# A change to a kernel

A Trainium2 kernel in Tile. Each change is traced through the code before it is run; then its result is given, and at the end why.

## The inputs

From the reference program:

~~~python
D_MODEL = 1024
BATCH = 1
SEQ = 1024
DEPTH = 2
GRID_W = 64
CTX_LEN = 256
EPS = 1e-6
LRU_WIDTH = D_MODEL
LRU_HEADS = 8
LRU_HEAD_DIM = LRU_WIDTH // LRU_HEADS
LRU_C = 8.0
CONV_W = 4
CONV_LEFT = 2
FNET_WIDTH = D_MODEL
FNET_GROUPS = 4
FNET_GROUP_DIM = FNET_WIDTH // FNET_GROUPS
EVEN_IN = 2 * (LRU_WIDTH + FNET_WIDTH)
EVEN_MIX = LRU_WIDTH + FNET_WIDTH
RET_HEADS = 4
RET_QK_DIM = D_MODEL // RET_HEADS
RET_V_DIM = 2 * D_MODEL // RET_HEADS
RET_QK = RET_HEADS * RET_QK_DIM
RET_MIX = RET_HEADS * RET_V_DIM
ODD_IN = 2 * RET_QK + 2 * RET_MIX
CHUNK = 128
ROPE_THETA = 10000.0
ROPE_FREQS = RET_QK_DIM // 4
kernel_name = 'hybrid_rglru_fourier_retention_prefix_trunk'
_drawn_inputs = setup_inputs
def setup_inputs(seed: int = 0):
    key = jax.random.key(seed)
    ks = jax.random.split(key, 21)
    n_even = (DEPTH + 1) // 2
    n_odd = DEPTH // 2
    f32 = jnp.float32
    def nrm(k, shape, scale):
        return scale * jax.random.normal(k, shape, f32)
    u = jax.random.uniform(ks[16], (n_even, 2, LRU_WIDTH), f32, 0.9, 0.999)
    a = u ** (1.0 / LRU_C)
    base_lg = jnp.log1p(-jnp.exp2(-5.0 - jnp.arange(RET_HEADS, dtype=f32)))
    return {
        'x': nrm(ks[0], (BATCH, SEQ, D_MODEL), 1.0),
        'c': nrm(ks[1], (BATCH, D_MODEL), 1.0),
        'ctx': nrm(ks[2], (BATCH, CTX_LEN, D_MODEL), 1.0),
        'c_ctx': nrm(ks[3], (D_MODEL,), 1.0),
        'mod_w': nrm(ks[4], (DEPTH, D_MODEL, 3 * D_MODEL), D_MODEL ** -0.5),
        'mod_b': nrm(ks[5], (DEPTH, 3 * D_MODEL), 0.01),
        'pre_g': 1.0 + nrm(ks[6], (DEPTH, D_MODEL), 0.02),
        'post_g': 1.0 + nrm(ks[7], (DEPTH, D_MODEL), 0.02),
        'mix_w_in': nrm(ks[8], (n_even, D_MODEL, EVEN_IN), D_MODEL ** -0.5),
        'mix_w_out': nrm(ks[9], (n_even, EVEN_MIX, D_MODEL), EVEN_MIX ** -0.5),
        'conv_w': nrm(ks[10], (n_even, CONV_W, LRU_WIDTH), CONV_W ** -0.5),
        'conv_b': nrm(ks[11], (n_even, LRU_WIDTH), 0.01),
        'lru_wa': nrm(ks[12], (n_even, 2, LRU_HEADS, LRU_HEAD_DIM, LRU_HEAD_DIM), LRU_HEAD_DIM ** -0.5),
        'lru_ba': nrm(ks[13], (n_even, 2, LRU_WIDTH), 0.01),
        'lru_wx': nrm(ks[14], (n_even, 2, LRU_HEADS, LRU_HEAD_DIM, LRU_HEAD_DIM), LRU_HEAD_DIM ** -0.5),
        'lru_bx': nrm(ks[15], (n_even, 2, LRU_WIDTH), 0.01),
        'lru_lam': jnp.log(a) - jnp.log1p(-a),
        'fnet_w': nrm(ks[17], (n_even, FNET_GROUPS, FNET_GROUP_DIM, FNET_GROUP_DIM), FNET_GROUP_DIM ** -0.5),
        'ret_w_in': nrm(ks[18], (n_odd, D_MODEL, ODD_IN), D_MODEL ** -0.5),
        'ret_w_out': nrm(ks[19], (n_odd, RET_MIX, D_MODEL), RET_MIX ** -0.5),
        'ret_log_gamma': base_lg * jnp.exp(nrm(ks[20], (n_odd, 2, RET_HEADS), 0.05)),
    }
def setup_inputs(seed=0):
    import zlib
    import numpy as np
    out = dict(_drawn_inputs(seed))
    spreads = {}
    factors = {'post_g': 2.754, 'conv_b': 4.414, 'lru_ba': 30.412, 'lru_bx': 8.0}
    for name, (base, spread) in spreads.items():
        noise = np.random.default_rng([zlib.crc32(name.encode()), seed]).standard_normal(out[name].shape)
        drawn = base * np.exp(spread * noise) if base else spread * noise
        out[name] = jnp.asarray(drawn.astype(out[name].dtype))
    for name, factor in factors.items():
        out[name] = (out[name] * factor).astype(out[name].dtype)
    return out
~~~

## The kernel

This version passes the check below. Parts that the changes do not touch are left out, as marked.

~~~python
from contextlib import ExitStack
import numpy as np
import concourse.bass as bass
import concourse.tile as tile
from concourse import mybir
F32 = mybir.dt.float32
F32R = mybir.dt.float32r
AF = mybir.ActivationFunctionType
ALU = mybir.AluOpType
AX = mybir.AxisListType
PSUM = bass.MemoryType.PSUM
DRAM = bass.MemoryType.DRAM
P = 128
D = 1024
T = 1024
TC = 256
NT = T + TC
KT = D // P
EPS = 1e-6
H = 4
NCH = T // P
CHUNKS = [(0, 256), (256, 512), (768, 512)]
def build(nc, tc, I, out, dbg=None):
    ctx = ExitStack()
    with ctx:
        _build(ctx, nc, tc, I, out, dbg or {})
def _build(ctx, nc, tc, I, out, dbg):
    def mm(o, a, b, start, stop):
        nc.tensor.matmul(o, lhsT=a, rhs=b, start=start, stop=stop)
    def low(o, x, h, eng=None):
        hh = h.bitcast(F32)
        if eng is nc.gpsimd:
            nc.gpsimd.tensor_tensor(out=o, in0=x, in1=hh, op=ALU.subtract)
        else:
            nc.vector.tensor_tensor(out=o, in0=x, in1=hh, op=ALU.subtract)
    def split(x, h, l, he="a", le="v"):
        if he == "a":
            nc.scalar.copy(h, x)
        else:
            nc.vector.tensor_copy(h, x)
        low(l, x, h, nc.gpsimd if le == "g" else None)
    def acc3(o, ah, al, bh, bl, start, stop):
        mm(o, ah, bh, start, False)
        mm(o, ah, bl, False, False)
        mm(o, al, bh, False, stop)
    def pool(name, bufs=1, side=None, space=None):
        kw = dict(name=name, bufs=bufs)
        if side:
            kw["side"] = side
        if space:
            kw["space"] = space
        if space is not DRAM:
            kw["reuse_waits"] = "tile"
        return tc.alloc_tile_pool(**kw)
    dram = pool("dram", space=DRAM)
    yb_d = dram.tile([KT, P, NT], F32, name="yb_d")
    x1_d = dram.tile([KT, P, T], F32, name="x1_d")
    qs_d = dram.tile([H, P, NCH, 384], F32, name="qs_d")
    k_d = dram.tile([H, 10, P, 256], F32, name="k_d")
    v_d = dram.tile([H, 10, P, 512], F32, name="v_d")
    g_d = dram.tile([H, P, NCH, 4, P], F32, name="g_d")
    cp = pool("const")
    ones = cp.tile([P, P], F32, name="ones")
    nc.vector.memset(ones, 1.0)
    eps_t = cp.tile([P, 1], F32, name="eps_t")
    nc.vector.memset(eps_t, EPS)
    ident = cp.tile([P, P], F32, name="ident")
    nc.scalar.dma_start(ident, I["ident"])
    sel = cp.tile([P, 2], F32, name="sel")
    nc.scalar.dma_start(sel, I["sel"])
    modb = cp.tile([P, 2, 24], F32, name="modb")
    nc.scalar.dma_start(modb, I["modb"])
    gcol = cp.tile([P, 2, 2, 8], F32, name="gcol")
    nc.scalar.dma_start(gcol, I["gcol"])
    convw = cp.tile([P, 5, 8], F32, name="convw")
    nc.scalar.dma_start(convw, I["convw"])
    lrub = cp.tile([P, 3, 2, 8], F32, name="lrub")
    nc.scalar.dma_start(lrub, I["lrub"])
    cc = cp.tile([P, 8, 2], F32, name="cc")
    nc.scalar.dma_start(cc, I["cc"])
    s32 = cp.tile([P, 8, 32], F32, name="s32")
    nc.vector.memset(s32, 0.0)
    nc.scalar.activation(s32[:, :, 0:2], cc, AF.Silu)
    gs = cp.tile([P, 2, 8, 2], F32, name="gs")
    sh = cp.tile([P, 2, 8, 2], F32, name="sh")
    gp = cp.tile([P, 2, 8, 2], F32, name="gp")
    sc1 = cp.tile([P, 2, 8], F32, name="sc1")
    nc.vector.tensor_scalar(out=sc1, in0=modb[:, :, 8:16], scalar1=1.0, scalar2=None, op0=ALU.add)
    sp8 = cp.tile([P, 2, 8], F32, name="sp8")
    sn8 = cp.tile([P, 2, 8], F32, name="sn8")
    def softplus():
        t = [cp.tile([P, 2, 8], F32, name=f"spt{i}") for i in range(5)]
        lam = lrub[:, 2]
        nc.vector.tensor_scalar(out=t[0], in0=lam, scalar1=-1.0, scalar2=None, op0=ALU.mult)
        nc.vector.tensor_tensor(out=t[1], in0=t[0], in1=lam, op=ALU.max)
        nc.scalar.activation(t[2], t[1], AF.Exp, scale=-1.0)
        nc.vector.tensor_scalar(out=t[3], in0=t[2], scalar1=2.0, scalar2=None, op0=ALU.add)
        nc.vector.reciprocal(t[1], t[3])
        nc.vector.tensor_tensor(out=t[2], in0=t[2], in1=t[1], op=ALU.mult)
        nc.vector.tensor_tensor(out=t[3], in0=t[2], in1=t[2], op=ALU.mult)
        nc.vector.tensor_scalar(out=t[4], in0=t[3], scalar1=1.0 / 19, scalar2=None, op0=ALU.mult)
        for n in (17, 15, 13, 11, 9, 7, 5, 3):
            nc.vector.scalar_tensor_tensor(out=t[4], in0=t[4], scalar=1.0 / n, in1=t[3], op0=ALU.add, op1=ALU.mult)
        nc.vector.scalar_tensor_tensor(out=t[4], in0=t[4], scalar=1.0, in1=t[2], op0=ALU.add, op1=ALU.mult)
        nc.vector.tensor_scalar(out=t[0], in0=t[0], scalar1=0.0, scalar2=None, op0=ALU.max)
        nc.vector.scalar_tensor_tensor(out=t[4], in0=t[4], scalar=2.0, in1=t[0], op0=ALU.mult, op1=ALU.add)
        nc.vector.tensor_scalar(out=sp8, in0=t[4], scalar1=8.0, scalar2=None, op0=ALU.mult)
        nc.vector.tensor_scalar(out=sn8, in0=t[4], scalar1=-8.0, scalar2=None, op0=ALU.mult)
    def mod_piece(pl, psl, src):
        raw = pl.tile([P, 8, 256], F32, tag="modw", name="modw")
        nc.sync.dma_start(raw, src)
        a = psl.tile([P, 512], F32, tag="aux", name="mod_a", bufs=4)
        for k in range(8):
            j = k % 4
            nc.tensor.matmul(a[32 * j:32 * j + 32, 0:256], lhsT=s32[:, k, :], rhs=raw[:, k, :],
                             start=(k < 4), stop=(k >= 4), tile_position=(0, 32 * j))
        r = pl.tile([P, 256], F32, tag="modr", name="modr")
        nc.vector.tensor_copy(r, a[:, 0:256])
        c4 = psl.tile([P, 512], F32, tag="aux", name="mod_c", bufs=4)
        for h in range(2):
            mm(c4[:, 2 * h:2 * h + 2], r[:, h * P:(h + 1) * P], sel, True, True)
        return c4
    def mod_pre(pl, psl, l, f):
        c4 = mod_piece(pl, psl, I["modA"][l, f])
        nc.vector.tensor_scalar(out=sh[:, l, f, :], in0=c4[:, 0:2], scalar1=modb[:, l, f:f + 1], scalar2=None, op0=ALU.add)
        nc.vector.tensor_scalar(out=gs[:, l, f, :], in0=c4[:, 2:4], scalar1=sc1[:, l, f:f + 1],
                                scalar2=gcol[:, 0, l, f:f + 1], op0=ALU.add, op1=ALU.mult)
    def mod_gate(pl, psl, l, i):
        c4 = mod_piece(pl, psl, I["modG"][l, i])
        for h in range(2):
            f = 2 * i + h
            nc.vector.tensor_scalar(out=gp[:, l, f, :], in0=c4[:, 2 * h:2 * h + 2], scalar1=modb[:, l, 16 + f:17 + f],
                                    scalar2=gcol[:, 1, l, f:f + 1], op0=ALU.add, op1=ALU.mult)
    def rstd_into(r, ss):
        nc.scalar.activation(r, ss, AF.Sqrt, bias=eps_t, scale=1.0 / D)
        nc.vector.reciprocal(r, r)
    xp = pool("xop")
    def xtile(k):
        return (xp.tile([P, NT], F32R, tag=f"xh{k}", name=f"xh{k}"), xp.tile([P, NT], F32R, tag=f"xl{k}", name=f"xl{k}"))
    wp = pool("w0", side="right")
    fc = pool("fconst")
    ps = pool("ps0", space=PSUM)
    def wtile(src, off=0):
        raw = wp.tile([P, 8, P], F32, tag="wr", name="wr", bufs=2)
        wh = wp.tile([P, 8, P], F32R, tag="wh", name="wh", bufs=2)
        wl = wp.tile([P, 8, P], F32R, tag="wl", name="wl", bufs=2)
        if off:
            with tc.high_priority(offset=off):
                nc.sync.dma_start(raw, src)
                split(raw, wh, wl)
        else:
            nc.sync.dma_start(raw, src)
            split(raw, wh, wl)
        return wh, wl
    hx = [None] * KT
    sp = pool("start")
    xr = []
    for f in range(KT):
        t = sp.tile([P, NT], F32, tag=f"xr{f}", name=f"xr{f}")
# ... lines 160 to 162 left out
    sst = [ps.tile([P, 512], F32, tag="mm", name="ss", bufs=4) for _ in CHUNKS]
    for f in range(KT):
        for i, (c0, cn) in enumerate(CHUNKS):
            sq = sp.tile([P, 512], F32, tag="sq", name="sq", bufs=3)
            nc.scalar.activation(sq[:, :cn], xr[f][:, c0:c0 + cn], AF.Square)
            mm(sst[i][:, :cn], ones, sq[:, :cn], f == 0, f == KT - 1)
    rs = sp.tile([P, NT], F32, name="rs")
    for i, (c0, cn) in enumerate(CHUNKS):
        rstd_into(rs[:, c0:c0 + cn], sst[i][:, :cn])
    for f in range(KT):
        mod_pre(sp, ps, 0, f)
        hx[f] = xtile(f)
        hh, hl = hx[f]
        for c0, cn in CHUNKS:
# ... lines 177 to 183 left out
    def proj0(n, off):
        wh, wl = wtile(I["win"][n], off)
        for c0, cn in CHUNKS:
            o = ps.tile([P, 512], F32, tag="mm", name="pj", bufs=4)
            for k in range(KT):
                hh, hl = hx[k]
                acc3(o[:, :cn], wh[:, k, :], wl[:, k, :], hh[:, c0:c0 + cn], hl[:, c0:c0 + cn], k == 0, k == KT - 1)
            yield c0, cn, o
    dft = {}
    cts = fc.tile([P, 260], F32, name="cts")
    nc.scalar.dma_start(cts, I["dftx"])
    cd = fc.tile([P, 2, 2, 256], F32, name="cd")
    nc.scalar.dma_start(cd, I["cd"])
    dh = fc.tile([P, 2, 1028], F32R, name="dh")
    dl = fc.tile([P, 2, 1028], F32R, name="dl")
    COSE, COSO, SINE, SINO = (0, 258), (258, 256), (514, 256), (770, 258)
    fp = pool("four")
    for j in range(2):
        for b in range(2):
            s = slice(b * 514, (b + 1) * 514)
            dr = fp.tile([P, 514], F32, tag="fw", name="dr", bufs=1)
            nc.scalar.dma_start(dr, I["dftc"][:, j, s])
            split(dr, dh[:, j, s], dl[:, j, s])
    for g in range(4):
        fw = fp.tile([P, 2, 256], F32, tag="fw", name="fw")
        nc.sync.dma_start(fw, I["fw"][g])
        cw = []
        for m in range(2):
            pc = ps.tile([P, 2, 256], F32, tag="aux", name="cwp", bufs=4)
# ... lines 213 to 215 left out
            f_ = fp.tile([P, 2, 256], F32, tag=f"cwf{m}", name=f"cwf{m}")
            h_ = fp.tile([P, 2, 256], F32R, tag=f"cwh{m}", name=f"cwh{m}")
            l_ = fp.tile([P, 2, 256], F32R, tag=f"cwl{m}", name=f"cwl{m}")
# ... lines 219 to 223 left out
        for ct in range(2):
            z = fp.tile([P, NT + 2], F32, tag="z", name="z", bufs=1)
# ... lines 226 to 230 left out
            s2 = fp.tile([P, 4], F32, tag="zsp", name="zsp", bufs=2)
            zz = []
            for e, op in ((0, ALU.add), (1, ALU.subtract)):
                w = fp.tile([P, 512], F32, tag=f"ze{e}", name=f"ze{e}", bufs=1)
                wc = fp.tile([P, P], F32, tag=f"zc{e}", name=f"zc{e}", bufs=2)
# ... lines 236 to 239 left out
                wh = fp.tile([P, 512], F32R, tag=f"zh{e}", name=f"zh{e}", bufs=2)
                wl = fp.tile([P, 512], F32R, tag=f"zl{e}", name=f"zl{e}", bufs=2)
# ... lines 242 to 247 left out
        A = {}
        Ac = []
        for e in range(2):
            f_, h_, l_ = cw[e]
            for par in range(2):
                pa = ps.tile([P, 2, 256], F32, tag="aux", name="pa", bufs=4)
# ... lines 254 to 258 left out
                ah = fp.tile([P, 2, 256], F32R, tag=f"ah{e}{par}", name="ah")
                al = fp.tile([P, 2, 256], F32R, tag=f"al{e}{par}", name="al")
                split(pa, ah, al)
                A[e, par] = (ah, al)
            pa = ps.tile([P, 2, 256], F32, tag="aux", name="pac", bufs=4)
            for ct in range(2):
                mm(pa[:, 0, :], zf[ct][e][0], f_[:, ct, :], ct == 0, ct == 1)
            a = fp.tile([P, 256], F32, tag=f"ac{e}", name="ac")
            nc.scalar.copy(a, pa[:, 0, :])
            Ac.append(a)
        for ct in range(2):
            cs = slice(ct * P, (ct + 1) * P)
            pn = ps.tile([P, 512], F32, tag="aux", name="pn", bufs=4)
            for k in range(2):
                mm(pn[:, 0:2], cw[0][0][:, k, cs], zsp[k][:, 0:2], k == 0, k == 1)
            nb = fp.tile([P, 4], F32, tag="nb", name="nb", bufs=2)
            nc.vector.tensor_copy(nb[:, 0:2], pn[:, 0:2])
            nc.vector.tensor_scalar(out=nb[:, 2:4], in0=pn[:, 0:2], scalar1=-1.0, scalar2=None, op0=ALU.mult)
            def dftmm(e, par, blk):
                o = ps.tile([P, 512], F32, tag="aux", name="pd", bufs=4)
                b0, bn = blk
                ah, al = A[e, par]
                for j in range(2):
                    acc3(o[:, :bn], ah[:, j, cs], al[:, j, cs], dh[:, j, b0:b0 + bn], dl[:, j, b0:b0 + bn], j == 0, j == 1)
                return o
            pe = dftmm(0, 0, COSE)
            po = dftmm(0, 1, COSO)
            spe = fp.tile([P, 258], F32, tag="spe", name="spe")
            nc.scalar.activation(spe[:, 0:258:2], pe[:, 0:258:2], AF.Identity, bias=nb[:, 0:1], scale=1.0)
            nc.scalar.activation(spe[:, 1:258:2], pe[:, 1:258:2], AF.Identity, bias=nb[:, 2:3], scale=1.0)
            u = fp.tile([P, 256], F32, tag="u", name="u")
# ... lines 290 to 294 left out
            sqe = fp.tile([P, 256], F32, tag="sqe", name="sqe")
            nc.scalar.copy(sqe, qe[:, 0:256])
            v = fp.tile([P, 256], F32, tag="v", name="v")
# ... lines 298 to 300 left out
            y = fp.tile([P, NT], F32, tag="y", name="y", bufs=2)
            L = TC
# ... lines 303 to 308 left out
            pcx = ps.tile([P, 2, 130], F32, tag="aux", name="pcx", bufs=4)
            for e in range(2):
                mm(pcx[:, e, :], Ac[e][:, cs], cts[:, e * 130:(e + 1) * 130], True, True)
            spc = fp.tile([P, 130], F32, tag="spc", name="spc")
# ... lines 313 to 316 left out
            for c0, cn, o in proj0(24 + 2 * g + ct, 120):
                s = fp.tile([P, 512], F32, tag="sgb", name="sgb", bufs=2)[:, :cn]
# ... lines 319 to 325 left out
    yap = pool("ya", side="right")
    lp = pool("lru")
    ya = []
    softplus()
    NZ = NT + 2
    ZCH = [(0, 256), (258, 512), (770, 512)]
    last_sqrt = None
    def after(ins, prev):
        if prev is not None:
            tc.add_manual_dep(ins, prev.name, mybir.DependencyInfo(mybir.DependencyClass.NoSync, mybir.DependencyReason.DATA),
                              reason="table order")
    for n in range(8):
        xa = lp.tile([P, NZ + 4], F32, tag="xa", name="xa", bufs=1)
# ... lines 339 to 341 left out
        for c0, cn, o in proj0(n, 140):
            d0 = c0 + 2 if c0 == 0 else c0 + 4
            nc.scalar.copy(xa[:, d0:d0 + cn], o[:, :cn])
        z = lp.tile([P, NZ], F32, tag="z", name="zl", bufs=1)
        nc.scalar.activation(z, xa[:, 0:NZ], AF.Identity, bias=convw[:, 4, n:n + 1], scale=convw[:, 0, n:n + 1])
# ... lines 347 to 352 left out
        zh = lp.tile([P, NZ], F32R, tag="zh", name="zlh", bufs=1)
        zl = lp.tile([P, NZ], F32R, tag="zl", name="zll", bufs=1)
        split(z, zh, zl, le="g")
        gr = lp.tile([P, 4, P], F32, tag="gr", name="gr", bufs=1)
        gh = lp.tile([P, 4, P], F32R, tag="gh", name="gh", bufs=2)
        gl = lp.tile([P, 4, P], F32R, tag="gl", name="gl", bufs=2)
        with tc.high_priority(offset=100):
            nc.sync.dma_start(gr, I["lruw"][n])
            split(gr, gh, gl)
        yt = yap.tile([P, NT], F32, tag=f"ya{n}", name=f"ya{n}")
        first_sig = []
        prev_y = {}
        steps = []
        for d in range(2):
            order = [0, 1, 2] if d == 0 else [0, 2, 1]
            for ci in order:
                steps.append((d, ci))
        rt, it, tt, at = {}, {}, {}, {}
        lastins = last_sqrt
        sigs = []
        for d, ci in steps:
            z0, cn = ZCH[ci]
            for gi, dst in ((0, rt), (1, it)):
                o = ps.tile([P, 512], F32, tag="aux", name="pg", bufs=4)
                acc3(o[:, :cn], gh[:, 2 * d + gi, :], gl[:, 2 * d + gi, :], zh[:, z0:z0 + cn], zl[:, z0:z0 + cn], True, True)
                t = lp.tile([P, 512], F32, tag=f"g{gi}", name=f"g{gi}", bufs=3)
                ins = nc.scalar.activation(t[:, :cn], o[:, :cn], AF.Sigmoid, bias=lrub[:, gi, d, n:n + 1], scale=1.0)
                sigs.append(ins)
                dst[d, ci] = t
        hprev = {}
        for d, ci in steps:
            z0, cn = ZCH[ci]
            r, i_ = rt[d, ci][:, :cn], it[d, ci][:, :cn]
            t = lp.tile([P, 512], F32, tag="tt", name="tt", bufs=2)[:, :cn]
            nc.scalar.activation(t, r, AF.Tanh, scale=sp8[:, d, n:n + 1])
            nc.scalar.activation(r, r, AF.Exp, scale=sn8[:, d, n:n + 1])
            a2 = lp.tile([P, 512], F32, tag="a2", name="a2", bufs=1)[:, :cn]
            nc.scalar.activation(a2, r, AF.Square)
            nc.vector.scalar_tensor_tensor(out=t, in0=a2, scalar=1.0, in1=t, op0=ALU.add, op1=ALU.mult)
            nc.scalar.activation(t, t, AF.Sqrt)
            nc.vector.tensor_tensor(out=i_, in0=i_, in1=z[:, z0:z0 + cn], op=ALU.mult)
            nc.vector.tensor_tensor(out=t, in0=t, in1=i_, op=ALU.mult)
            y0 = CHUNKS[ci][0]
            if d == 0:
                o = yt[:, y0:y0 + cn]
                init = 0.0 if ci == 0 else yt[:, y0 - 1:y0]
                nc.vector.tensor_tensor_scan(out=o, data0=r, data1=t, initial=init, op0=ALU.mult, op1=ALU.add)
            else:
                hb = lp.tile([P, 512], F32, tag="hb", name="hb", bufs=3)
                init = 0.0 if ci == 0 else hprev["b"]
                nc.vector.tensor_tensor_scan(out=hb[:, 0:cn][:, ::-1], data0=r[:, ::-1], data1=t[:, ::-1], initial=init,
                                             op0=ALU.mult, op1=ALU.add)
                hprev["b"] = hb[:, 0:1]
                hprev[ci] = hb
        for ci in (0, 2, 1):
            y0, cn = CHUNKS[ci]
            nc.vector.tensor_tensor(out=yt[:, y0:y0 + cn], in0=yt[:, y0:y0 + cn], in1=hprev[ci][:, :cn], op=ALU.add)
        for c0, cn, o in proj0(16 + n, 140):
            s = lp.tile([P, 512], F32, tag="sga", name="sga", bufs=2)[:, :cn]
            nc.scalar.activation(s, o[:, :cn], AF.Sigmoid)
            nc.vector.tensor_tensor(out=s, in0=o[:, :cn], in1=s, op=ALU.mult)
            nc.vector.tensor_tensor(out=yt[:, c0:c0 + cn], in0=yt[:, c0:c0 + cn], in1=s, op=ALU.mult)
        ya.append(yt)
        if "ya" in dbg:
            nc.sync.dma_start(dbg["ya"][n], yt)
    lp.release()
    ap_ = pool("acc")
    acc = [ap_.tile([P, NT], F32, tag=f"acc{f}", name=f"acc{f}") for f in range(KT)]
    ep = pool("ep")
    yx = []
    for k in range(KT):
        hh, hl = xtile(k)
        raw = ep.tile([P, NT], F32, tag="ybr", name="ybr", bufs=2)
# ... lines 426 to 428 left out
    def outproj0(f, half, xs):
        wh, wl = wtile(I["wout0"][f, half], 120)
        for c0, cn in CHUNKS:
            o = ps.tile([P, 512], F32, tag="mm", name="po", bufs=4)
            for k in range(KT):
                hh, hl = xs[k]
                acc3(o[:, :cn], wh[:, k, :], wl[:, k, :], hh[:, c0:c0 + cn], hl[:, c0:c0 + cn], k == 0, k == KT - 1)
            yield c0, cn, o
    for f in range(KT):
        for c0, cn, o in outproj0(f, 1, yx):
            nc.scalar.copy(acc[f][:, c0:c0 + cn], o[:, :cn])
    ax = []
    for k in range(KT):
        hh, hl = xtile(k)
        split(ya[k], hh, hl)
        ax.append((hh, hl))
    ssum = ep.tile([P, NT], F32, name="ssum")
    for f in range(KT):
        for c0, cn, o in outproj0(f, 0, ax):
# ... lines 448 to 451 left out
            else:
                sq = ep.tile([P, 512], F32, tag="sq", name="sq", bufs=2)[:, :cn]
# ... lines 454 to 457 left out
    yap.release()
    wp.release()
    mp = pool("modp", side="right")
    for i in range(4):
        mod_gate(mp, ps, 0, i)
    for f in range(KT):
        mod_pre(mp, ps, 1, f)
    for i in range(4):
        mod_gate(mp, ps, 1, i)
    hx = [xtile(f) for f in range(KT)]
    np_ = pool("normp")
    for ci, (c0, cn) in enumerate(CHUNKS):
        s = slice(c0, c0 + cn)
        j = 1 if ci == 0 else 0
        o = ps.tile([P, 512], F32, tag="aux", name="ssb", bufs=4)
        mm(o[:, :cn], ones, ssum[:, s], True, True)
        r = np_.tile([P, 512], F32, tag="rs", name="rs1", bufs=2)[:, :cn]
        rstd_into(r, o[:, :cn])
        o2 = ps.tile([P, 512], F32, tag="aux", name="ssb2", bufs=4)
        for f in range(KT):
            xi = np_.tile([P, 512], F32, tag="xi", name="xi", bufs=2)[:, :cn]
# ... lines 479 to 486 left out
            sq = ep.tile([P, 512], F32, tag="sq", name="sq", bufs=2)[:, :cn]
            nc.scalar.activation(sq, acc[f][:, s], AF.Square)
            mm(o2[:, :cn], ones, sq, f == 0, f == KT - 1)
        r2 = np_.tile([P, 512], F32, tag="rs", name="rs2", bufs=2)[:, :cn]
# ... lines 491 to 498 left out
    mp.release()
# ... lines 500 to 503 left out
    ps = pool("ps1", space=PSUM)
# ... lines 505 to 507 left out
    rope = rp.tile([P, 2, T], F32, name="rope")
    nc.sync.dma_start(rope, I["rope"])
    mskE = rp.tile([P, 4, P], F32, name="mskE")
    nc.sync.dma_start(mskE, I["mskE"])
    lg = lc.tile([P, 8], F32, name="lg")
    nc.sync.dma_start(lg, I["lg"].partition_broadcast(P))
    kx = lc.tile([P, 6], F32, name="kx")
    nc.sync.dma_start(kx, I["kx"])
    qx = lc.tile([P, 2, P], F32, name="qx")
    nc.sync.dma_start(qx, I["qx"])
    qd = lc.tile([P, H, 2, P], F32, name="qd")
    kd = lc.tile([P, H, 6], F32, name="kd")
    cdec = lc.tile([P, 8], F32, name="cdec")
    msk = rp.tile([P, H, P], F32, name="msk")
    for d in range(2):
        for h in range(H):
# ... lines 524 to 527 left out
            t = rp.tile([P, P], F32, tag="mt", name="mt", bufs=2)
# ... lines 529 to 534 left out
    nc.scalar.activation(cdec, lg, AF.Exp, scale=128.0)
    nc.vector.tensor_scalar(out=kd, in0=kd, scalar1=1.0 / 16, scalar2=None, op0=ALU.mult)
    def w1tile(i, off):
        raw = w1.tile([P, 8, 256], F32, tag="wr", name="wr1", bufs=2)
        wh = w1.tile([P, 8, 256], F32R, tag="wh", name="wh1", bufs=2)
        wl = w1.tile([P, 8, 256], F32R, tag="wl", name="wl1", bufs=2)
        with tc.high_priority(offset=off):
            nc.sync.dma_start(raw, I["w1"][i])
            split(raw, wh, wl)
        return wh, wl
    fp = pool("fstage")
    for h in range(H):
        qs = fp.tile([P, NCH, 384], F32, tag="qs", name="qs", bufs=1)
        kt_ = fp.tile([P, 2, T], F32, tag="kt", name="kt", bufs=1)
        for which in range(2):
            wh, wl = w1tile(h * 6 + which, 150)
            for hf in range(2):
                c0 = TC + hf * 512
                pp = []
                for m in range(2):
                    o = ps.tile([P, 512], F32, tag="mm", name="pqk", bufs=4)
# ... lines 556 to 562 left out
                tm = [fp.tile([P, 512], F32, tag=f"rt{i}", name=f"rt{i}", bufs=1) for i in range(4)]
# ... lines 564 to 576 left out
            if which == 1:
                for j in range(2):
                    o = ps.tile([P, 512], F32, tag="v", name="pkc", bufs=2)
# ... lines 580 to 583 left out
                    t = fp.tile([P, 256], F32, tag="ks", name="ks", bufs=3)
                    nc.scalar.copy(t, o[:, 0:256])
                    nc.sync.dma_start(k_d[h, j], t)
        for c in range(NCH):
            cs = slice(c * P, (c + 1) * P)
            o = ps.tile([P, 384], F32, tag="kt", name="pkt", bufs=2)
            for m in range(2):
                nc.tensor.transpose(o[:, m * P:(m + 1) * P], kt_[:, m, cs], ident)
            t = fp.tile([P, 256], F32, tag="ks", name="ks", bufs=3)
# ... lines 593 to 598 left out
        for vh in range(2):
            wh, wl = w1tile(h * 6 + 2 + vh, 150)
            for j in range(10):
                o = ps.tile([P, 512], F32, tag="v", name="pv", bufs=2)
# ... lines 603 to 606 left out
                t = fp.tile([P, 256], F32, tag="vs", name="vs", bufs=3)
                nc.scalar.copy(t, o[:, 0:256])
                nc.sync.dma_start(v_d[h, j, :, vh * 256:(vh + 1) * 256], t)
        for gh_ in range(2):
            wh, wl = w1tile(h * 6 + 4 + gh_, 150)
            for m in range(2):
                for hf in range(2):
                    c0 = TC + hf * 512
                    o = ps.tile([P, 512], F32, tag="mm", name="pgt", bufs=4)
# ... lines 616 to 619 left out
                    t = fp.tile([P, 4, P], F32, tag="gt", name="gt", bufs=3)
# ... lines 621 to 627 left out
    ps = pool("ps2", space=PSUM)
    gp_ = pool("ret")
    hacc = [gp_.tile([P, T], F32, tag=f"ha{f}", name=f"ha{f}") for f in range(KT)]
    def load_kv(h, j):
        kr = gp_.tile([P, 256], F32, tag="kr", name="kr", bufs=3)
        vr = gp_.tile([P, 512], F32, tag="vr", name="vr", bufs=3)
        nc.sync.dma_start(kr, k_d[h, j])
        nc.sync.dma_start(vr, v_d[h, j])
        vh = gp_.tile([P, 512], F32R, tag="vh", name="vh", bufs=3)
        vl = gp_.tile([P, 512], F32R, tag="vl", name="vl", bufs=3)
        split(vr, vh, vl, le="g")
        return kr, vh, vl
    def kdec(kr, col):
        kh = gp_.tile([P, 256], F32R, tag="kh", name="kh", bufs=3)
        kl = gp_.tile([P, 256], F32R, tag="kl", name="kl", bufs=3)
        nc.scalar.activation(kh, kr, AF.Copy, scale=col)
        nc.vector.scalar_tensor_tensor(out=kl, in0=kr, scalar=col, in1=kh.bitcast(F32), op0=ALU.mult, op1=ALU.subtract)
        return kh, kl
    def dstate(ks, vs, m, o, start, stop):
        acc3(o, ks[0][:, m * P:(m + 1) * P], ks[1][:, m * P:(m + 1) * P], vs[0], vs[1], start, stop)
    def outproj1(h, hf, ys):
        for f in range(KT):
            raw = gp_.tile([P, 4, P], F32, tag="wr", name="wr2", bufs=2)
            wh = gp_.tile([P, 4, P], F32R, tag="wh", name="wh2", bufs=2)
            wl = gp_.tile([P, 4, P], F32R, tag="wl", name="wl2", bufs=2)
            nc.sync.dma_start(raw, I["wout1"][h, f])
            split(raw, wh, wl)
            o = ps.tile([P, 512], F32, tag="h", name="ph", bufs=2)
# ... lines 656 to 662 left out
    for h in range(H):
        kv = [load_kv(h, j) for j in range(2)]
        sf = gp_.tile([P, 2, 512], F32, tag="sf", name="sf", bufs=2)
        sb = [None] * NCH
        sb[7] = gp_.tile([P, 2, 512], F32, tag="sb", name="sb", bufs=9)
        for d, dst in ((1, sb[7]), (0, sf)):
            ks = [kdec(kv[j][0], kd[:, h, 2 + 2 * d + j:3 + 2 * d + j]) for j in range(2)]
            for m in range(2):
                o = ps.tile([P, 512], F32, tag="ds", name="pds", bufs=3)
# ... lines 672 to 674 left out
        for c in range(7, 0, -1):
            kr, vh, vl = load_kv(h, 2 + c)
            kb = kdec(kr, kd[:, h, 1:2])
            sb[c - 1] = gp_.tile([P, 2, 512], F32, tag="sb", name="sb", bufs=9)
            for m in range(2):
                o = ps.tile([P, 512], F32, tag="ds", name="pds", bufs=3)
# ... lines 681 to 684 left out
        for c in range(NCH):
            qr = gp_.tile([P, 384], F32, tag="qr", name="qr", bufs=2)
            nc.sync.dma_start(qr, qs_d[h, :, c, :])
            gt = gp_.tile([P, 4, P], F32, tag="gt", name="gt2", bufs=2)
# ... lines 689 to 691 left out
            sch = gp_.tile([P, P], F32R, tag="sch", name="sch", bufs=2)
            scl = gp_.tile([P, P], F32R, tag="scl", name="scl", bufs=2)
            split(qr[:, 256:384], sch, scl)
            o = ps.tile([P, 512], F32, tag="o", name="po", bufs=2)
            acc3(o, sch, scl, vh, vl, True, False)
            for d, st in ((0, sf), (1, sb[c])):
                q = gp_.tile([P, 2, P], F32, tag="qf", name="qf", bufs=2)
                qh = gp_.tile([P, 2, P], F32R, tag="qh", name="qh", bufs=2)
                ql = gp_.tile([P, 2, P], F32R, tag="ql", name="ql", bufs=2)
# ... lines 701 to 703 left out
                for m in range(2):
                    sth = gp_.tile([P, 512], F32R, tag=f"sh{d}{m}", name="sth", bufs=1)
                    stl = gp_.tile([P, 512], F32R, tag=f"sl{d}{m}", name="stl", bufs=1)
                    split(st[:, m, :], sth, stl, le="g" if d else "v")
                    acc3(o, qh[:, m, :], ql[:, m, :], sth, stl, False, d == 1 and m == 1)
            if "o" in dbg:
                od = gp_.tile([P, 512], F32, tag="od", name="od", bufs=1)
                nc.vector.tensor_copy(od, o)
                nc.sync.dma_start(dbg["o"][h, c], od)
            if c < 7:
                kf = kdec(kr, kd[:, h, 0:1])
                sf2 = gp_.tile([P, 2, 512], F32, tag="sf", name="sf", bufs=2)
                for m in range(2):
                    po = ps.tile([P, 512], F32, tag="ds", name="pds", bufs=3)
# ... lines 718 to 721 left out
            st6 = gp_.tile([P, 6], F32, tag="st6", name="st6", bufs=3)
            mv = gp_.tile([P, 4], F32, tag="mv", name="mv", bufs=3)
# ... lines 724 to 728 left out
            hn = gp_.tile([P, 512], F32, tag="hn", name="hn", bufs=2)
            nc.scalar.activation(hn, o, AF.Identity, bias=mv[:, 3:4], scale=mv[:, 2:3])
            pt = ps.tile([P, 4, P], F32, tag="t", name="pt", bufs=1)
            for m in range(4):
                nc.tensor.transpose(pt[:, m, :], hn[:, m * P:(m + 1) * P], ident)
            yf = gp_.tile([P, 4, P], F32, tag="yf", name="yf", bufs=1)
            nc.vector.tensor_tensor(out=yf, in0=pt, in1=gt, op=ALU.mult)
            if c % 4 == 0:
                ys = (gp_.tile([P, 4, 512], F32R, tag="yh", name="yh", bufs=2), gp_.tile([P, 4, 512], F32R, tag="yl", name="yl", bufs=2))
# ... lines 738 to 741 left out
    for hf in range(2):
        s = slice(hf * 512, (hf + 1) * 512)
        o = ps.tile([P, 512], F32, tag="o", name="ssb3", bufs=2)
        ss = gp_.tile([P, 512], F32, tag="sb", name="fss", bufs=9)
        for f in range(KT):
            if f == 0:
                nc.scalar.activation(ss, hacc[f][:, s], AF.Square)
            else:
                sq = gp_.tile([P, 512], F32, tag="vr", name="fsq", bufs=3)
# ... lines 751 to 753 left out
        r = gp_.tile([P, 512], F32, tag="sb", name="fr", bufs=9)
        rstd_into(r, o)
        for f in range(KT):
            xi = gp_.tile([P, 512], F32, tag="hn", name="fxi", bufs=2)
# ... lines 758 to 767 left out
def _consts():
# ... lines 769 to 771 left out
    sel = np.zeros((P, 2), f32)
# ... lines 773 to 779 left out
    def tw(s, n, fn):
        a = (s[..., None] * np.arange(n)) % T
        return (fn(2 * np.pi * a / T) / 32).astype(f32)
# ... lines 783 to 790 left out
    col = np.tile(np.arange(64, dtype=f32), 16)
# ... lines 792 to 798 left out
def _layout(x, c, ctx, c_ctx, mod_w, mod_b, pre_g, post_g, mix_w_in, mix_w_out, conv_w, conv_b,
# ... lines 800 to 805 left out
    m = mod_w.reshape(2, KT, P, 3, KT, P)
    a["modA"] = m[:, :, :, 0:2].transpose(0, 4, 2, 1, 3, 5).reshape(2, KT, P, KT, 256)
    a["modG"] = m[:, :, :, 2].reshape(2, KT, P, 4, 256).transpose(0, 3, 2, 1, 4)
# ... lines 809 to 826 left out
def kernel(**inputs):
# ... lines 828 to 830 left out
    arrays, I = {}, {}
    given = _layout(**{k: np.asarray(v) for k, v in inputs.items()})
    given.update(_consts())
    for name, v in given.items():
        v = np.ascontiguousarray(v)
        arrays[f"in_{name}"] = v
        I[name] = nc.dram_tensor(f"in_{name}", v.shape, mybir.dt.from_np(v.dtype), kind="ExternalInput").ap()
    out = nc.dram_tensor("out", (P, KT, T), F32, kind="ExternalOutput").ap()
# ... lines 839 to 844 left out
~~~

## The check

Each version is built for the chip and then run in the instruction-level simulator with its race detector on. The run must end, and the outputs must be finite and agree with the reference within bounds. A version can fail by a data race, a semaphore race, a deadlock, NaN or inf, wrong values, a read of memory that it has not written, or a refusal by the build. The simulator fills memory that was never written with NaN and refuses most reads of bytes that still belong to an earlier tile. Tile gives a tile its slot at its first write; tiles of one tag take their slots in the order in which the code first writes them, while other ready work may be reordered; a deadlock over slots is found when the kernel is built.

## Change 1, to the kernel above

~~~diff
--- before.py
+++ after.py
@@ -19,6 +19,7 @@
 EPS = 1e-6
 H = 4
 NCH = T // P
+WRB = 4
 CHUNKS = [(0, 256), (256, 512), (768, 512)]
 def build(nc, tc, I, out, dbg=None):
     ctx = ExitStack()
@@ -53,6 +54,7 @@
             kw["reuse_waits"] = "tile"
         return tc.alloc_tile_pool(**kw)
     dram = pool("dram", space=DRAM)
+    ya_d = dram.tile([KT, P, NT], F32, name="ya_d")
     yb_d = dram.tile([KT, P, NT], F32, name="yb_d")
     x1_d = dram.tile([KT, P, T], F32, name="x1_d")
     qs_d = dram.tile([H, P, NCH, 384], F32, name="qs_d")
@@ -106,30 +108,25 @@
         nc.vector.scalar_tensor_tensor(out=t[4], in0=t[4], scalar=2.0, in1=t[0], op0=ALU.mult, op1=ALU.add)
         nc.vector.tensor_scalar(out=sp8, in0=t[4], scalar1=8.0, scalar2=None, op0=ALU.mult)
         nc.vector.tensor_scalar(out=sn8, in0=t[4], scalar1=-8.0, scalar2=None, op0=ALU.mult)
-    def mod_piece(pl, psl, src):
-        raw = pl.tile([P, 8, 256], F32, tag="modw", name="modw")
-        nc.sync.dma_start(raw, src)
-        a = psl.tile([P, 512], F32, tag="aux", name="mod_a", bufs=4)
+    def mod_cols(l, part, f):
+        raw = wp.tile([P, 8, P], F32, tag="wr", name="modw", bufs=WRB)
+        nc.sync.dma_start(raw, I["modw"][l, part * 8 + f])
+        a = ps.tile([P, 512], F32, tag="aux", name="mod_a", bufs=4)
         for k in range(8):
             j = k % 4
-            nc.tensor.matmul(a[32 * j:32 * j + 32, 0:256], lhsT=s32[:, k, :], rhs=raw[:, k, :],
+            nc.tensor.matmul(a[32 * j:32 * j + 32, 0:P], lhsT=s32[:, k, :], rhs=raw[:, k, :],
                              start=(k < 4), stop=(k >= 4), tile_position=(0, 32 * j))
-        r = pl.tile([P, 256], F32, tag="modr", name="modr")
-        nc.vector.tensor_copy(r, a[:, 0:256])
-        c4 = psl.tile([P, 512], F32, tag="aux", name="mod_c", bufs=4)
-        for h in range(2):
-            mm(c4[:, 2 * h:2 * h + 2], r[:, h * P:(h + 1) * P], sel, True, True)
-        return c4
-    def mod_pre(pl, psl, l, f):
-        c4 = mod_piece(pl, psl, I["modA"][l, f])
-        nc.vector.tensor_scalar(out=sh[:, l, f, :], in0=c4[:, 0:2], scalar1=modb[:, l, f:f + 1], scalar2=None, op0=ALU.add)
-        nc.vector.tensor_scalar(out=gs[:, l, f, :], in0=c4[:, 2:4], scalar1=sc1[:, l, f:f + 1],
-                                scalar2=gcol[:, 0, l, f:f + 1], op0=ALU.add, op1=ALU.mult)
-    def mod_gate(pl, psl, l, i):
-        c4 = mod_piece(pl, psl, I["modG"][l, i])
-        for h in range(2):
-            f = 2 * i + h
-            nc.vector.tensor_scalar(out=gp[:, l, f, :], in0=c4[:, 2 * h:2 * h + 2], scalar1=modb[:, l, 16 + f:17 + f],
+        r = wp.tile([P, P], F32, tag="modr", name="modr", bufs=2)
+        nc.vector.tensor_copy(r, a[:, 0:P])
+        c = ps.tile([P, 512], F32, tag="aux", name="mod_c", bufs=4)
+        mm(c[:, 0:2], r, sel, True, True)
+        if part == 0:
+            nc.vector.tensor_scalar(out=sh[:, l, f, :], in0=c[:, 0:2], scalar1=modb[:, l, f:f + 1], scalar2=None, op0=ALU.add)
+        elif part == 1:
+            nc.vector.tensor_scalar(out=gs[:, l, f, :], in0=c[:, 0:2], scalar1=sc1[:, l, f:f + 1],
+                                    scalar2=gcol[:, 0, l, f:f + 1], op0=ALU.add, op1=ALU.mult)
+        else:
+            nc.vector.tensor_scalar(out=gp[:, l, f, :], in0=c[:, 0:2], scalar1=modb[:, l, 16 + f:17 + f],
                                     scalar2=gcol[:, 1, l, f:f + 1], op0=ALU.add, op1=ALU.mult)
     def rstd_into(r, ss):
         nc.scalar.activation(r, ss, AF.Sqrt, bias=eps_t, scale=1.0 / D)
@@ -141,7 +138,7 @@
     fc = pool("fconst")
     ps = pool("ps0", space=PSUM)
     def wtile(src, off=0):
-        raw = wp.tile([P, 8, P], F32, tag="wr", name="wr", bufs=2)
+        raw = wp.tile([P, 8, P], F32, tag="wr", name="wr", bufs=WRB)
         wh = wp.tile([P, 8, P], F32R, tag="wh", name="wh", bufs=2)
         wl = wp.tile([P, 8, P], F32R, tag="wl", name="wl", bufs=2)
         if off:
@@ -170,7 +167,8 @@
     for i, (c0, cn) in enumerate(CHUNKS):
         rstd_into(rs[:, c0:c0 + cn], sst[i][:, :cn])
     for f in range(KT):
-        mod_pre(sp, ps, 0, f)
+        mod_cols(0, 0, f)
+        mod_cols(0, 1, f)
         hx[f] = xtile(f)
         hh, hl = hx[f]
         for c0, cn in CHUNKS:
@@ -204,6 +202,7 @@
             dr = fp.tile([P, 514], F32, tag="fw", name="dr", bufs=1)
             nc.scalar.dma_start(dr, I["dftc"][:, j, s])
             split(dr, dh[:, j, s], dl[:, j, s])
+    rest = [(0, 2, f) for f in range(KT)] + [(1, p, f) for p in range(3) for f in range(KT)]
     for g in range(4):
         fw = fp.tile([P, 2, 256], F32, tag="fw", name="fw")
         nc.sync.dma_start(fw, I["fw"][g])
@@ -228,6 +227,8 @@
             for c0, cn, o in proj0(8 + 2 * g + ct, 120):
                 d0 = T + 1 if c0 == 0 else c0 - TC
                 nc.scalar.copy(z[:, d0:d0 + cn], o[:, :cn])
+            for _ in range(2):
+                mod_cols(*rest.pop(0))
             s2 = fp.tile([P, 4], F32, tag="zsp", name="zsp", bufs=2)
             zz = []
             for e, op in ((0, ALU.add), (1, ALU.subtract)):
@@ -323,18 +324,22 @@
         nc.sync.dma_start(dbg["yb"], yb_d)
     fp.release()
     fc.release()
-    yap = pool("ya", side="right")
     lp = pool("lru")
-    ya = []
     softplus()
     NZ = NT + 2
     ZCH = [(0, 256), (258, 512), (770, 512)]
-    last_sqrt = None
-    def after(ins, prev):
-        if prev is not None:
-            tc.add_manual_dep(ins, prev.name, mybir.DependencyInfo(mybir.DependencyClass.NoSync, mybir.DependencyReason.DATA),
+    tab = [None]
+    def intab(ins):
+        if tab[0] is not None:
+            tc.add_manual_dep(ins.ins, tab[0].ins.name, mybir.DependencyInfo(mybir.DependencyClass.NoSync, mybir.DependencyReason.DATA),
                               reason="table order")
+        tab[0] = ins
     for n in range(8):
+        sga = lp.tile([P, NT], F32, tag="sga", name="sga", bufs=2)
+        for c0, cn, o in proj0(16 + n, 140):
+            s = sga[:, c0:c0 + cn]
+            intab(nc.scalar.activation(s, o[:, :cn], AF.Sigmoid))
+            nc.vector.tensor_tensor(out=s, in0=o[:, :cn], in1=s, op=ALU.mult)
         xa = lp.tile([P, NZ + 4], F32, tag="xa", name="xa", bufs=1)
         nc.gpsimd.memset(xa[:, 0:2], 0.0)
         nc.gpsimd.memset(xa[:, 258:260], 0.0)
@@ -343,7 +348,8 @@
             d0 = c0 + 2 if c0 == 0 else c0 + 4
             nc.scalar.copy(xa[:, d0:d0 + cn], o[:, :cn])
         z = lp.tile([P, NZ], F32, tag="z", name="zl", bufs=1)
-        nc.scalar.activation(z, xa[:, 0:NZ], AF.Identity, bias=convw[:, 4, n:n + 1], scale=convw[:, 0, n:n + 1])
+        nc.vector.tensor_scalar(out=z, in0=xa[:, 0:NZ], scalar1=convw[:, 0, n:n + 1], scalar2=convw[:, 4, n:n + 1],
+                                op0=ALU.mult, op1=ALU.add)
         for tap in range(1, 4):
             nc.vector.scalar_tensor_tensor(out=z, in0=xa[:, tap:tap + NZ], scalar=convw[:, tap, n:n + 1], in1=z,
                                            op0=ALU.mult, op1=ALU.add)
@@ -352,69 +358,44 @@
             nc.sync.dma_start(dbg["z"][n, :, 256:], z[:, 258:])
         zh = lp.tile([P, NZ], F32R, tag="zh", name="zlh", bufs=1)
         zl = lp.tile([P, NZ], F32R, tag="zl", name="zll", bufs=1)
-        split(z, zh, zl, le="g")
+        split(z, zh, zl, he="v", le="g")
         gr = lp.tile([P, 4, P], F32, tag="gr", name="gr", bufs=1)
         gh = lp.tile([P, 4, P], F32R, tag="gh", name="gh", bufs=2)
         gl = lp.tile([P, 4, P], F32R, tag="gl", name="gl", bufs=2)
         with tc.high_priority(offset=100):
             nc.sync.dma_start(gr, I["lruw"][n])
-            split(gr, gh, gl)
-        yt = yap.tile([P, NT], F32, tag=f"ya{n}", name=f"ya{n}")
-        first_sig = []
-        prev_y = {}
-        steps = []
+            split(gr, gh, gl, he="v")
+        r = [lp.tile([P, NT], F32, tag=f"r{d}", name=f"r{d}", bufs=1) for d in range(2)]
+        b = [lp.tile([P, NT], F32, tag=f"b{d}", name=f"b{d}", bufs=1) for d in range(2)]
+        t = [lp.tile([P, NT], F32, tag=f"t{d}", name=f"t{d}", bufs=1) for d in range(2)]
         for d in range(2):
-            order = [0, 1, 2] if d == 0 else [0, 2, 1]
-            for ci in order:
-                steps.append((d, ci))
-        rt, it, tt, at = {}, {}, {}, {}
-        lastins = last_sqrt
-        sigs = []
-        for d, ci in steps:
-            z0, cn = ZCH[ci]
-            for gi, dst in ((0, rt), (1, it)):
-                o = ps.tile([P, 512], F32, tag="aux", name="pg", bufs=4)
-                acc3(o[:, :cn], gh[:, 2 * d + gi, :], gl[:, 2 * d + gi, :], zh[:, z0:z0 + cn], zl[:, z0:z0 + cn], True, True)
-                t = lp.tile([P, 512], F32, tag=f"g{gi}", name=f"g{gi}", bufs=3)
-                ins = nc.scalar.activation(t[:, :cn], o[:, :cn], AF.Sigmoid, bias=lrub[:, gi, d, n:n + 1], scale=1.0)
-                sigs.append(ins)
-                dst[d, ci] = t
-        hprev = {}
-        for d, ci in steps:
-            z0, cn = ZCH[ci]
-            r, i_ = rt[d, ci][:, :cn], it[d, ci][:, :cn]
-            t = lp.tile([P, 512], F32, tag="tt", name="tt", bufs=2)[:, :cn]
-            nc.scalar.activation(t, r, AF.Tanh, scale=sp8[:, d, n:n + 1])
-            nc.scalar.activation(r, r, AF.Exp, scale=sn8[:, d, n:n + 1])
-            a2 = lp.tile([P, 512], F32, tag="a2", name="a2", bufs=1)[:, :cn]
-            nc.scalar.activation(a2, r, AF.Square)
-            nc.vector.scalar_tensor_tensor(out=t, in0=a2, scalar=1.0, in1=t, op0=ALU.add, op1=ALU.mult)
-            nc.scalar.activation(t, t, AF.Sqrt)
-            nc.vector.tensor_tensor(out=i_, in0=i_, in1=z[:, z0:z0 + cn], op=ALU.mult)
-            nc.vector.tensor_tensor(out=t, in0=t, in1=i_, op=ALU.mult)
-            y0 = CHUNKS[ci][0]
-            if d == 0:
-                o = yt[:, y0:y0 + cn]
-                init = 0.0 if ci == 0 else yt[:, y0 - 1:y0]
-                nc.vector.tensor_tensor_scan(out=o, data0=r, data1=t, initial=init, op0=ALU.mult, op1=ALU.add)
-            else:
-                hb = lp.tile([P, 512], F32, tag="hb", name="hb", bufs=3)
-                init = 0.0 if ci == 0 else hprev["b"]
-                nc.vector.tensor_tensor_scan(out=hb[:, 0:cn][:, ::-1], data0=r[:, ::-1], data1=t[:, ::-1], initial=init,
-                                             op0=ALU.mult, op1=ALU.add)
-                hprev["b"] = hb[:, 0:1]
-                hprev[ci] = hb
-        for ci in (0, 2, 1):
-            y0, cn = CHUNKS[ci]
-            nc.vector.tensor_tensor(out=yt[:, y0:y0 + cn], in0=yt[:, y0:y0 + cn], in1=hprev[ci][:, :cn], op=ALU.add)
-        for c0, cn, o in proj0(16 + n, 140):
-            s = lp.tile([P, 512], F32, tag="sga", name="sga", bufs=2)[:, :cn]
-            nc.scalar.activation(s, o[:, :cn], AF.Sigmoid)
-            nc.vector.tensor_tensor(out=s, in0=o[:, :cn], in1=s, op=ALU.mult)
-            nc.vector.tensor_tensor(out=yt[:, c0:c0 + cn], in0=yt[:, c0:c0 + cn], in1=s, op=ALU.mult)
-        ya.append(yt)
-        if "ya" in dbg:
-            nc.sync.dma_start(dbg["ya"][n], yt)
+            for gi, dst in ((0, r[d]), (1, b[d])):
+                for (z0, cn), (c0, _) in zip(ZCH, CHUNKS):
+                    o = ps.tile([P, 512], F32, tag="aux", name="pg", bufs=4)
+                    acc3(o[:, :cn], gh[:, 2 * d + gi, :], gl[:, 2 * d + gi, :], zh[:, z0:z0 + cn], zl[:, z0:z0 + cn], True, True)
+                    intab(nc.scalar.activation(dst[:, c0:c0 + cn], o[:, :cn], AF.Sigmoid, bias=lrub[:, gi, d, n:n + 1], scale=1.0))
+            nc.vector.tensor_tensor(out=b[d][:, 0:TC], in0=b[d][:, 0:TC], in1=z[:, 0:TC], op=ALU.mult)
+            nc.vector.tensor_tensor(out=b[d][:, TC:], in0=b[d][:, TC:], in1=z[:, TC + 2:], op=ALU.mult)
+        for d in range(2):
+            intab(nc.scalar.activation(t[d], r[d], AF.Tanh, scale=sp8[:, d, n:n + 1]))
+        for d in range(2):
+            intab(nc.scalar.activation(r[d], r[d], AF.Exp, scale=sn8[:, d, n:n + 1]))
+            a2 = lp.tile([P, NT], F32, tag="a2", name="a2", bufs=1)
+            nc.scalar.activation(a2, r[d], AF.Square)
+            nc.vector.scalar_tensor_tensor(out=t[d], in0=a2, scalar=1.0, in1=t[d], op0=ALU.add, op1=ALU.mult)
+        for d in range(2):
+            intab(nc.scalar.activation(t[d], t[d], AF.Sqrt))
+            nc.vector.tensor_tensor(out=b[d], in0=b[d], in1=t[d], op=ALU.mult)
+        nc.vector.tensor_tensor_scan(out=t[0], data0=r[0], data1=b[0], initial=0.0, op0=ALU.mult, op1=ALU.add)
+        nc.vector.tensor_tensor_scan(out=t[1][:, 0:TC][:, ::-1], data0=r[1][:, 0:TC][:, ::-1], data1=b[1][:, 0:TC][:, ::-1],
+                                     initial=0.0, op0=ALU.mult, op1=ALU.add)
+        nc.vector.tensor_tensor_scan(out=t[1][:, TC:][:, ::-1], data0=r[1][:, TC:][:, ::-1], data1=b[1][:, TC:][:, ::-1],
+                                     initial=t[1][:, 0:1], op0=ALU.mult, op1=ALU.add)
+        nc.vector.tensor_tensor(out=t[0], in0=t[0], in1=t[1], op=ALU.add)
+        nc.vector.tensor_tensor(out=sga, in0=t[0], in1=sga, op=ALU.mult)
+        nc.sync.dma_start(ya_d[n], sga)
+    if "ya" in dbg:
+        nc.sync.dma_start(dbg["ya"], ya_d)
     lp.release()
     ap_ = pool("acc")
     acc = [ap_.tile([P, NT], F32, tag=f"acc{f}", name=f"acc{f}") for f in range(KT)]
@@ -422,7 +403,7 @@
     yx = []
     for k in range(KT):
         hh, hl = xtile(k)
-        raw = ep.tile([P, NT], F32, tag="ybr", name="ybr", bufs=2)
+        raw = ep.tile([P, NT], F32, tag="ybr", name="ybr", bufs=3)
         nc.sync.dma_start(raw, yb_d[k])
         split(raw, hh, hl)
         yx.append((hh, hl))
@@ -440,7 +421,9 @@
     ax = []
     for k in range(KT):
         hh, hl = xtile(k)
-        split(ya[k], hh, hl)
+        raw = ep.tile([P, NT], F32, tag="ybr", name="yar", bufs=3)
+        nc.sync.dma_start(raw, ya_d[k])
+        split(raw, hh, hl)
         ax.append((hh, hl))
     ssum = ep.tile([P, NT], F32, name="ssum")
     for f in range(KT):
@@ -455,15 +438,7 @@
                 nc.vector.tensor_tensor(out=ssum[:, s], in0=ssum[:, s], in1=sq, op=ALU.add)
         if "y0" in dbg:
             nc.sync.dma_start(dbg["y0"][f], acc[f])
-    yap.release()
     wp.release()
-    mp = pool("modp", side="right")
-    for i in range(4):
-        mod_gate(mp, ps, 0, i)
-    for f in range(KT):
-        mod_pre(mp, ps, 1, f)
-    for i in range(4):
-        mod_gate(mp, ps, 1, i)
     hx = [xtile(f) for f in range(KT)]
     np_ = pool("normp")
     for ci, (c0, cn) in enumerate(CHUNKS):
@@ -496,7 +471,6 @@
             nc.scalar.activation(a, a, AF.Identity, bias=sh[:, 1, f, j:j + 1], scale=gs[:, 1, f, j:j + 1])
             nc.vector.tensor_copy(hh[:, s], a)
             low(hl[:, s], a, hh[:, s], nc.gpsimd)
-    mp.release()
     np_.release()
     ep.release()
     ap_.release()
@@ -803,9 +777,7 @@
     a["xT"] = x[0].T.reshape(KT, P, T).transpose(1, 0, 2)
     a["cT"] = ctx[0].T.reshape(KT, P, TC).transpose(1, 0, 2)
     a["cc"] = np.stack([c[0].reshape(KT, P).T, c_ctx.reshape(KT, P).T], axis=2)
-    m = mod_w.reshape(2, KT, P, 3, KT, P)
-    a["modA"] = m[:, :, :, 0:2].transpose(0, 4, 2, 1, 3, 5).reshape(2, KT, P, KT, 256)
-    a["modG"] = m[:, :, :, 2].reshape(2, KT, P, 4, 256).transpose(0, 3, 2, 1, 4)
+    a["modw"] = mod_w.reshape(2, KT, P, 24, P).transpose(0, 3, 2, 1, 4)
     a["modb"] = mod_b.reshape(2, 24, P).transpose(2, 0, 1)
     a["gcol"] = np.stack([pre_g, post_g]).reshape(2, 2, KT, P).transpose(3, 0, 1, 2)
     a["win"] = mix_w_in[0].reshape(KT, P, 32, P).transpose(2, 1, 0, 3)
~~~

### Trace

1. Hunks in order.
   - `WRB = 4` is a new constant.
   - `ya_d` is a new DRAM tile `[KT, P, NT]`.
   - `mod_cols(l, part, f)` replaces `mod_piece`/`mod_pre`/`mod_gate`. It uses `wp` tags `wr` (bufs=WRB) and `modr` (bufs=2), and PSUM `aux`.
   - `wtile` gives `wr` 4 slots instead of 2.
   - The start loop calls `mod_cols(0,0,f)` and `mod_cols(0,1,f)`.
   - A list `rest` is built, and two entries are popped per trip of the first `ct` loop.
   - The `ya` pool goes. The LRU loop is rewritten on whole-row tiles, `intab` orders table use, and results go to `ya_d`.
   - `ybr` gets bufs=3 and is reused to reload `ya_d`.
   - The `modp` block and its release go.
   - `_layout` gives one `modw` array.

2. `modw` shape and index. `mod_w.reshape(2, KT, P, 24, P).transpose(0, 3, 2, 1, 4)` is (2, 24, P, KT, P). `I["modw"][l, part * 8 + f]` is `[P, 8, P]`, which matches `raw`. Columns `part*1024 + f*128` are those that `modb[:, l, 0:8]`, `8:16` and `16:24` serve. Indices run 0 to 23, so they are in bounds.

3. `mod_cols` matmuls. `lhsT=s32[:, k, :]` has 32 columns, and the output is partitions 32j to 32j+32, columns 0:128, at `tile_position=(0, 32 * j)`. For k=0..3 each quadrant starts; for k=4..7 each accumulates and stops. The Trainium skill's PSUM page clears the bits per bank and per written quadrant, so the four starts do not clear one another. `r` copies 128 columns, and `mm(c[:, 0:2], r, sel, True, True)` gives `[P, 2]`. All of `a[:, 0:P]` is written before the copy.

4. Are all modulation columns produced? `rest` holds (0,2,0..7), then (1,0,0..7), (1,1,0..7) and (1,2,0..7): 8 + 24 = 32 entries. The pops are `for _ in range(2)` inside `for ct in range(2)` inside `for g in range(4)`.
   - g=0, ct=0 takes (0,2,0) and (0,2,1).
   - g=2, ct=0 takes (1,0,0) and (1,0,1).
   - g=3, ct=1 takes (1,0,6) and (1,0,7).
   
   That is 16 calls. The second `ct` loop (the one with `proj0(24 + 2 * g + ct, 120)`) and the LRU loop gain none. The hunk headers' offsets carry from one hunk to the next with no unseen insertion.

5. Who else writes layer 1's scale and gate? The removed block did `mod_pre(mp, ps, 1, f)` and `mod_gate(mp, ps, 1, i)`. Now `gs[:, 1]` and `gp[:, 1]` have no writer. The layer-1 norm still has `scale=gs[:, 1, f, j:j + 1]`, a printed line that executes for every f. So a run reaching it reads bytes of `gs` never written; `const` sits at the bottom of the stack and the tile was written only for l=0. This is certain on every schedule if the kernel is built.

6. Space in the Fourier phase. `wp` is live with `const`, `xop`, `fconst` and `four`. Bytes per partition:
   - `xop`: 16 tiles of 1280×4 = 81920.
   - `wp`: `wr` 4×4096 = 16384, `wh` 8192, `wl` 8192, `modr` 2×512 = 1024, so 33792.
   - `fconst`: `cts` 1040, `cd` 4096, `dh` 8224, `dl` 8224, so 21584.
   - `const`: `ones` and `ident` 1024, `s32` 1024, and the small tiles bring it to about 3800.

7. `four`, from printed tiles only:
   - `fw` tag: 2056 (`dr` is the larger).
   - `cwf`, `cwh`, `cwl` for two m: 12288.
   - `z`: 5128. `zsp` and `nb`: 64.
   - `ze0`, `ze1`: 4096. `zc0`, `zc1`: 2048.
   - `zh`, `zl`, two e, bufs=2: 16384.
   - `ah`, `al`, four pairs: 16384.
   - `ac0`, `ac1`: 2048.
   - `spe` 1032; `u`, `sqe`, `v` 3072.
   - `y` 10240, `spc` 520, `sgb` 4096.
   
   Sum: 79456. Tiles in left-out lines could only add to it.

8. Total: 81920 + 33792 + 21584 + 3800 + 79456 = 220552 bytes. The Trainium skill's SBUF page gives 224 KiB active and about 208 KiB usable after the descriptor scratch; 208 KiB is 212992. The excess is 7560 bytes. Does the old version also exceed it by this count? It had `wr` at 2×4096 and no `modr` in `wp`: 220552 − 8192 − 1024 = 211336, which fits by 1656. The count is therefore consistent with the version that passes, and 9216 added bytes do not fit into 1656.

9. Could something free the space? `xp` is kept, since the later `proj0` calls read `hx`. `fc.release()` and `fp.release()` come after the loop, and `wp.release()` much later. Removing `modw`/`modr` from `sp` shrinks only `start`, whose old peak (about 193 KB from printed tiles) is not the binding one. Removing `ya` helps only later phases. The excess remains.

10. Later phases for comparison. LRU: `lp` is 5144 + 5128 + 10256 + 10240 + 30720 + 5120 + 10240 = 76848; with `xop`, `wp` and `const` that is about 196360, which fits. Output projection: `acc` 40960 and `ep` 15360 + 5120 + 4096 give about 185 KB. Only the Fourier phase is over.

11. LRU data flow. `r`, `b` and `t` are filled by chunk through `CHUNKS` offsets and cover 0:1280. `b[d][:, TC:]` meets `z[:, TC + 2:]`, both 1024 wide, which skips the two gap columns. The forward scan runs 0..1279 with initial 0, as the chunked carry did. The backward context scan runs first, and `initial=t[1][:, 0:1]` is its last written element, matching the old order 0, 2, 1. `a2` is filled by `Square` before it is used. No wrong index appears.

12. `intab` adds NoSync edges from each listed activation to the one listed before it in code order. The slots in the chain, `sga` (bufs=2) and the bufs=1 tiles, are written in that same order, and the two `r`, `b`, `t` tags are distinct. No cycle shows. `ya_d[n]` is written by DMA and reloaded as `ya_d[k]` through a tracked tile, so Tile supplies the wait.

13. Shared `wr` tag. Both users first write it by DMA in code order, and each reader (`split` or the matmuls) depends on no later `wr` tile. No slot cycle is seen.

14. Weighing. Two faults stand. The unwritten `gs[:, 1]` would be met only in simulation. The Fourier phase's 220552 bytes against about 208 KiB would be met when pools are placed, before any instruction runs. The forecast is a refusal by the build for lack of SBUF space; if the allocator had more room, the read of unwritten `gs` would fail instead.

Verdict before the run: the build refuses it (chance of passing: 2 in 100).

### Result

The version was refused by the build.

~~~text
ValueError: Not enough space for pool "four" with 77.75 kb per partition, max_allocated=0 in MemoryType.SB. There was 70.09375 kb per partition left
  Pool allocated at kernel.py:55
  line 812, in kernel: build(nc, tc, I, out)
  line 27, in build: _build(ctx, nc, tc, I, out, dbg or {})
  line 740, in _build: cp.release()
~~~

## Trying a fix

Steps 6 to 8 found the overflow: the message's pool "four" needs 77.75 kb against 70.09375 kb left, so 7.65625 kb must go; `WRB = 2` frees 8. Steps 4 and 5 found the unwritten `gs[:, 1]`: four pops per trip over eight trips empty `rest`.

~~~diff
--- before.py
+++ after.py
@@ -20,5 +20,5 @@
 H = 4
 NCH = T // P
-WRB = 4
+WRB = 2
 CHUNKS = [(0, 256), (256, 512), (768, 512)]
 def build(nc, tc, I, out, dbg=None):
@@ -228,5 +228,5 @@
                 d0 = T + 1 if c0 == 0 else c0 - TC
                 nc.scalar.copy(z[:, d0:d0 + cn], o[:, :cn])
-            for _ in range(2):
+            for _ in range(4):
                 mod_cols(*rest.pop(0))
             s2 = fp.tile([P, 4], F32, tag="zsp", name="zsp", bufs=2)
~~~

Two fewer `wr` slots of 4 KiB leave 78.09375 kb for the 77.75 kb of "four", a margin of 352 bytes; the later pools have more room. Eight trips of four pops make all 32 `rest` calls, before `gs` and `gp` are read. The new risks are a slot cycle, as `mod_cols` and `wtile` share two `wr` slots, and a fault in the rewritten LRU loop that the refusal hid. First writes in code order make the cycle unlikely. Chance of passing: 80 in 100.

The patched version passed the check.

The run confirms that the patched version fits and passes, though not on a chip; the two hunks were not tested apart. The patch cures the fault: the room for `four` suffices by 352 bytes, and all 32 entries of `rest` are called. It gives up the change's two added `wr` slots, so weight loads can run less far ahead; the shared tag and `modr` remain.

## Why change 1 failed

Pools live together share one partition's space, as the message implies by counting the room left per partition. The pool `wp` outlives the Fourier phase, so its growth is taken from `four`. Before the change 1376 bytes were spare, which protected these lines.

For the second fault, each column of a tile that is read as an activation's `scale` needs a writer first: the removed `modp` block had written layer 1's.

On a chip. The build refuses this version, so no program exists and nothing reaches a chip.

The trace in hindsight. The forecast was right, and the cause too. Step 8 decided it, by adding the pools and setting 9216 new bytes against the old spare room. One step is false in a detail that does not bear on the forecast: step 11 has `t` filled by chunk, but `intab(nc.scalar.activation(t[d], r[d], AF.Tanh, scale=sp8[:, d, n:n + 1]))` fills each `t[d]` in one whole-row write; only `r` and `b` are filled by chunk.

Its shortfall of 7560 compares with 7840 in the message, and its old slack of 1656 with 1376. Step 7's 79456 lacks only 160 bytes, which rounding each tile up to 32 bytes supplies. Step 7 left open tiles in left-out lines; the message's size for `four` shows none that add to it. The estimate of about 3800 for `const` is not settled.

The second fault, `gs[:, 1]` and `gp[:, 1]` with no writer after 16 of the 32 `rest` entries, follows from the code but showed in no run, as the build stopped first. The patched version does not have it.

To carry over. When a change adds slots or a tag to an SBUF pool that stays allocated through a later phase, add up in bytes every SBUF pool live in the fullest phase, with each tile padded to 32 bytes, and compare the growth with the room that was spare before.
